# Shortened kernel tail: final RMSNorm statistics, Newton refinement, activation table preload, and output stores split into six pieces

A Trainium2 kernel in raw Bass, reviewed for correctness before it was run.

## The reference

~~~python
import math
import jax, jax.numpy as jnp
from jax import lax
import numpy as np
D_MODEL = 2048
BATCH = 1
SEQ = 256
DEPTH = 1
DEC_BATCH = 8
DEC_SEQ = 8
PAST_LEN = 256
PAGE_SIZE = 128
GLA_HEADS = 4
GLA_DK = 128
GLA_DV = 256
GLA_KW = GLA_HEADS * GLA_DK
GLA_VW = GLA_HEADS * GLA_DV
GLA_RANK = 16
GLA_TAU = 16.0
GLA_CHUNK = 64
FOX_HEADS = 8
FOX_DH = 128
FOX_W = FOX_HEADS * FOX_DH
FOX_BLOCK = 128
D_FF = ((8 * D_MODEL + 3 * 256 - 1) // (3 * 256)) * 256
EPS = 1e-6
IN_SPLITS = (GLA_KW, GLA_KW, GLA_VW, GLA_VW, GLA_RANK, FOX_W, FOX_W, FOX_W, FOX_HEADS, D_MODEL, D_MODEL)
D_IN = 2 * GLA_KW + 2 * GLA_VW + GLA_RANK + 3 * FOX_W + FOX_HEADS + 2 * D_MODEL
kernel_name = 'gla_fox_parallel_hybrid_step'
def rmsnorm(x, g):
    xf = x.astype(jnp.float32)
    y = xf * lax.rsqrt(jnp.mean(xf * xf, axis=-1, keepdims=True) + EPS)
    return (y * g.astype(jnp.float32)).astype(x.dtype)
def branch_inputs(x, g_attn, w_in, w_gla_a2, b_gla_a, b_fox_f):
    B, L = x.shape[0], x.shape[1]
    f32 = jnp.float32
    z = rmsnorm(x, g_attn) @ w_in
    offs = [int(o) for o in np.cumsum(IN_SPLITS)[:-1]]
    gq, gk, gv, gr, ga1, fq, fk, fv, ff, gate_a, gate_b = jnp.split(z, offs, axis=-1)
    heads = lambda t, h, d: t.astype(f32).reshape(B, L, h, d)
    log_a = jax.nn.log_sigmoid((ga1 @ w_gla_a2 + b_gla_a).astype(f32)) / GLA_TAU
    lf = jax.nn.log_sigmoid((ff + b_fox_f).astype(f32))
    return (heads(gq, GLA_HEADS, GLA_DK) * GLA_DK ** -0.5, heads(gk, GLA_HEADS, GLA_DK),
            heads(gv, GLA_HEADS, GLA_DV), gr, heads(log_a, GLA_HEADS, GLA_DK),
            heads(fq, FOX_HEADS, FOX_DH), heads(fk, FOX_HEADS, FOX_DH), heads(fv, FOX_HEADS, FOX_DH),
            lf, gate_a, gate_b)
def gla_chunked(q, k, v, log_a, s0):
    B, L = q.shape[0], q.shape[1]
    C = math.gcd(L, GLA_CHUNK)
    n = L // C
    to_chunks = lambda t: t.reshape(B, n, C, t.shape[2], t.shape[3]).transpose(1, 0, 3, 2, 4)
    causal = jnp.tril(jnp.ones((C, C), dtype=bool))
    def step(S, inp):
        qi, ki, vi, ai = inp
        b = jnp.cumsum(ai, axis=-2)
        q_dec = qi * jnp.exp(b)
        k_inv = ki * jnp.exp(-b)
        attn = jnp.where(causal, jnp.einsum('bhtd,bhsd->bhts', q_dec, k_inv), 0.0)
        o = jnp.einsum('bhtd,bhdv->bhtv', q_dec, S) + jnp.einsum('bhts,bhsv->bhtv', attn, vi)
        k_end = ki * jnp.exp(b[..., -1:, :] - b)
        S = S * jnp.exp(b[..., -1, :])[..., None] + jnp.einsum('bhsd,bhsv->bhdv', k_end, vi)
        return S, o
    S_fin, o = lax.scan(step, s0.astype(jnp.float32), (to_chunks(q), to_chunks(k), to_chunks(v), to_chunks(log_a)))
    o = o.transpose(1, 0, 3, 2, 4).reshape(B, L, q.shape[2], v.shape[3])
    return o, S_fin
def fox_prompt(q, k, v, lf):
    B, S, H, Dh = q.shape
    nb = S // FOX_BLOCK
    c = jnp.cumsum(lf, axis=1)
    cT = c.transpose(0, 2, 1)
    pos = jnp.arange(S)
    qb = q.reshape(B, nb, FOX_BLOCK, H, Dh).transpose(1, 0, 2, 3, 4)
    cb = cT.reshape(B, H, nb, FOX_BLOCK).transpose(2, 0, 1, 3)
    pb = pos.reshape(nb, FOX_BLOCK)
    scale = FOX_DH ** -0.5
    def block(args):
        qi, ci, pi = args
        s = jnp.einsum('bqhd,bkhd->bhqk', qi, k) * scale + (ci[..., None] - cT[:, :, None, :])
        s = jnp.where(pi[:, None] >= pos[None, :], s, -jnp.inf)
        p = jax.nn.softmax(s, axis=-1)
        return jnp.einsum('bhqk,bkhd->bqhd', p, v)
    o = lax.map(block, (qb, cb, pb))
    return o.transpose(1, 0, 2, 3, 4).reshape(B, S, H, Dh)
def fox_sample(q, k, v, lf, k_cache, v_cache, lf_cache, page_table):
    B, T, H, Dh = q.shape
    n_pages = page_table.shape[1]
    scale = FOX_DH ** -0.5
    lf_past = lf_cache[page_table].astype(jnp.float32).reshape(B, n_pages * PAGE_SIZE, H)
    c_past = jnp.cumsum(lf_past, axis=1)
    c_past = c_past - c_past[:, -1:, :]
    cq = jnp.cumsum(lf, axis=1).transpose(0, 2, 1)
    c_pages = c_past.reshape(B, n_pages, PAGE_SIZE, H).transpose(1, 0, 3, 2)
    def page_step(carry, inp):
        m, l, acc = carry
        pt, cp = inp
        kp = k_cache[pt].astype(jnp.float32)
        vp = v_cache[pt].astype(jnp.float32)
        s = jnp.einsum('bthd,bphd->bhtp', q, kp) * scale + (cq[..., None] - cp[:, :, None, :])
        m_new = jnp.maximum(m, s.max(axis=-1))
        corr = jnp.exp(m - m_new)
        p = jnp.exp(s - m_new[..., None])
        return (m_new, l * corr + p.sum(axis=-1), acc * corr[..., None] + jnp.einsum('bhtp,bphd->bhtd', p, vp)), None
    init = (jnp.full((B, H, T), -jnp.inf, jnp.float32), jnp.zeros((B, H, T), jnp.float32),
            jnp.zeros((B, H, T, Dh), jnp.float32))
    (m, l, acc), _ = lax.scan(page_step, init, (page_table.T, c_pages))
    s = jnp.einsum('bthd,bshd->bhts', q, k) * scale + (cq[..., None] - cq[:, :, None, :])
    s = jnp.where(jnp.tril(jnp.ones((T, T), dtype=bool)), s, -jnp.inf)
    m_new = jnp.maximum(m, s.max(axis=-1))
    corr = jnp.exp(m - m_new)
    p = jnp.exp(s - m_new[..., None])
    l = l * corr + p.sum(axis=-1)
    acc = acc * corr[..., None] + jnp.einsum('bhts,bshd->bhtd', p, v)
    return (acc / l[..., None]).transpose(0, 2, 1, 3)
def layer_tail(x, o_gla, gr, o_fox, gate_a, gate_b, g_gla_norm, w_pa, w_pb, w_o, g_ffn, w_gate, w_up, w_down):
    B, L = x.shape[0], x.shape[1]
    o_gla = o_gla * lax.rsqrt(jnp.mean(o_gla * o_gla, axis=-1, keepdims=True) + EPS)
    o_gla = (o_gla.reshape(B, L, GLA_VW) * g_gla_norm.astype(jnp.float32)).astype(x.dtype) * jax.nn.silu(gr)
    o_fox = o_fox.reshape(B, L, FOX_W).astype(x.dtype)
    merged = jax.nn.sigmoid(gate_a) * (o_gla @ w_pa) + jax.nn.sigmoid(gate_b) * (o_fox @ w_pb)
    x = x + merged @ w_o
    h = rmsnorm(x, g_ffn)
    return x + (jax.nn.silu(h @ w_gate) * (h @ w_up)) @ w_down
def setup_inputs(seed: int = 0) -> dict:
    key = jax.random.key(seed)
    ks = jax.random.split(key, 24)
    f32 = jnp.float32
    n_pages = PAST_LEN // PAGE_SIZE
    n_pool = (DEC_BATCH * n_pages * 5) // 4
    nrm = lambda k, shape, scale: jax.random.normal(k, shape, f32) * scale
    gain = lambda k, shape: 1.0 + 0.02 * jax.random.normal(k, shape, f32)
    page_table = jax.random.permutation(ks[6], n_pool)[: DEC_BATCH * n_pages].reshape(DEC_BATCH, n_pages).astype(jnp.int32)
    return {
        'x_prompt': nrm(ks[0], (BATCH, SEQ, D_MODEL), 1.0),
        'x_sample': nrm(ks[1], (DEC_BATCH, DEC_SEQ, D_MODEL), 1.0),
        'cache_k': nrm(ks[2], (DEPTH, n_pool, PAGE_SIZE, FOX_HEADS, FOX_DH), 1.0),
        'cache_v': nrm(ks[3], (DEPTH, n_pool, PAGE_SIZE, FOX_HEADS, FOX_DH), 1.0),
        'cache_lf': jax.nn.log_sigmoid(2.0 + jax.random.normal(ks[4], (DEPTH, n_pool, PAGE_SIZE, FOX_HEADS), f32)),
        'state_gla': nrm(ks[5], (DEPTH, DEC_BATCH, GLA_HEADS, GLA_DK, GLA_DV), 0.5),
        'page_table': page_table,
        'g_attn': gain(ks[7], (DEPTH, D_MODEL)),
        'w_in': nrm(ks[8], (DEPTH, D_MODEL, D_IN), D_MODEL ** -0.5),
        'w_gla_a2': nrm(ks[9], (DEPTH, GLA_RANK, GLA_KW), GLA_RANK ** -0.5),
        'b_gla_a': nrm(ks[10], (DEPTH, GLA_KW), 0.1),
        'b_fox_f': 2.0 + nrm(ks[11], (DEPTH, FOX_HEADS), 0.1),
        'g_gla_norm': gain(ks[12], (DEPTH, GLA_VW)),
        'w_pa': nrm(ks[13], (DEPTH, GLA_VW, D_MODEL), GLA_VW ** -0.5),
        'w_pb': nrm(ks[14], (DEPTH, FOX_W, D_MODEL), FOX_W ** -0.5),
        'w_o': nrm(ks[15], (DEPTH, D_MODEL, D_MODEL), D_MODEL ** -0.5),
        'g_ffn': gain(ks[16], (DEPTH, D_MODEL)),
        'w_gate': nrm(ks[17], (DEPTH, D_MODEL, D_FF), D_MODEL ** -0.5),
        'w_up': nrm(ks[18], (DEPTH, D_MODEL, D_FF), D_MODEL ** -0.5),
        'w_down': nrm(ks[19], (DEPTH, D_FF, D_MODEL), D_FF ** -0.5),
        'g_final': gain(ks[20], (D_MODEL,)),
    }
def reference(x_prompt, x_sample, cache_k, cache_v, cache_lf, state_gla, page_table, g_attn, w_in, w_gla_a2,
              b_gla_a, b_fox_f, g_gla_norm, w_pa, w_pb, w_o, g_ffn, w_gate, w_up, w_down, g_final):
    yp, ys = x_prompt, x_sample
    s_p, s_s, k_p, v_p, lf_p, k_s, v_s, lf_s = ([] for _ in range(8))
    for l in range(DEPTH):
        tail_w = (g_gla_norm[l], w_pa[l], w_pb[l], w_o[l], g_ffn[l], w_gate[l], w_up[l], w_down[l])
        gq, gk, gv, gr, log_a, fq, fk, fv, lf, ga, gb = branch_inputs(yp, g_attn[l], w_in[l], w_gla_a2[l], b_gla_a[l], b_fox_f[l])
        s0 = jnp.zeros((yp.shape[0], GLA_HEADS, GLA_DK, GLA_DV), jnp.float32)
        o_a, s_fin = gla_chunked(gq, gk, gv, log_a, s0)
        o_b = fox_prompt(fq, fk, fv, lf)
        yp = layer_tail(yp, o_a, gr, o_b, ga, gb, *tail_w)
        s_p.append(s_fin)
        k_p.append(fk)
        v_p.append(fv)
        lf_p.append(lf)
        gq, gk, gv, gr, log_a, fq, fk, fv, lf, ga, gb = branch_inputs(ys, g_attn[l], w_in[l], w_gla_a2[l], b_gla_a[l], b_fox_f[l])
        o_a, s_fin = gla_chunked(gq, gk, gv, log_a, state_gla[l])
        o_b = fox_sample(fq, fk, fv, lf, cache_k[l], cache_v[l], cache_lf[l], page_table)
        ys = layer_tail(ys, o_a, gr, o_b, ga, gb, *tail_w)
        s_s.append(s_fin)
        k_s.append(fk)
        v_s.append(fv)
        lf_s.append(lf)
    y_prompt = rmsnorm(yp, g_final)
    y_sample = rmsnorm(ys, g_final)
    return (y_prompt, y_sample, jnp.stack(s_p), jnp.stack(s_s), jnp.stack(k_p), jnp.stack(v_p), jnp.stack(lf_p),
            jnp.stack(k_s), jnp.stack(v_s), jnp.stack(lf_s))
_drawn_inputs = setup_inputs
def setup_inputs(seed=0):
    import zlib
    import numpy as np
    out = dict(_drawn_inputs(seed))
    spreads = {}
    factors = {'g_gla_norm': 8.0, 'g_ffn': 4.158, 'g_final': 8.266, 'cache_lf': 3.441}
    for name, (base, spread) in spreads.items():
        noise = np.random.default_rng([zlib.crc32(name.encode()), seed]).standard_normal(out[name].shape)
        drawn = base * np.exp(spread * noise) if base else spread * noise
        out[name] = __import__('jax').numpy.asarray(drawn.astype(out[name].dtype))
    for name, factor in factors.items():
        out[name] = (out[name] * factor).astype(out[name].dtype)
    return out
~~~

## The kernel before

This version passed the check below.

Parts that the change does not touch are left out, as marked.

~~~python
from contextlib import ExitStack
import numpy as np
import concourse.bass as bass
from concourse import mybir
F32 = mybir.dt.float32
F32R = mybir.dt.float32r
I32 = mybir.dt.int32
I8 = mybir.dt.int8
ALU = mybir.AluOpType
ACT = mybir.ActivationFunctionType
AX = mybir.AxisListType.X
ds = bass.ds
P = 128
EPS = 1e-6
NEVER = -3.0e38
SLOTS = 4
LEAD = 2
UNIT = 8
D, SEQ, NB, NT = 2048, 256, 8, 8
SAMPLE = NB * NT
T = SEQ + SAMPLE
GH, DK, DV = 4, 128, 256
FH, DH = 8, 128
PAGE, PAGES, POOL = 128, 2, 20
RANK = 16
KT = D // P
VT = DV // P
CH = 64
NC = SEQ // CH
CHUNKS, CT = 4, 11
FT = CHUNKS * CT
F = FT * P
GQ = 0
GK = GQ + GH * DK
GV = GK + GH * DK
GR = GV + GH * DV
GA1 = GR + GH * DV
FQ = GA1 + RANK
FK = FQ + FH * DH
FV = FK + FH * DH
FF = FV + FH * DH
GATE_A = FF + FH
GATE_B = GATE_A + D
D_IN = GATE_B + D
TURNS, JOBS = GH, 20
TURN_UNITS = 2 * JOBS
U_PROJECT = 2
U_MERGE = U_PROJECT + TURNS * TURN_UNITS
U_OUT = U_MERGE + 2 * KT
U_FFN = U_OUT + 2 * KT
U_CHUNK = 4 * CT + 2 * KT
UNITS = U_FFN + CHUNKS * U_CHUNK
J_PROJECT = 1
J_MERGE = J_PROJECT + TURNS * JOBS
J_OUT = J_MERGE + 2 * KT
J_FFN = J_OUT + KT
J_CHUNK = 2 * CT + KT
V0, V1, Q, K, R0, R1, FOX, GATES = 0, 1, 2, 3, 4, 5, 6, 12
G_ATTN, G_FFN, G_FINAL, G_GLA, B_GLA, B_FOX = 0, KT, 2 * KT, 3 * KT, 3 * KT + GH * VT, 3 * KT + GH * VT + GH
FOX_AT = (21, 31)
SIGNALS = """
weights_landed_0 weights_landed_1 weights_landed_2 weights_landed_3 pages_landed gains_landed a2_landed lf_past_landed
x_landed_0 x_landed_1 x_landed_2 x_landed_3 x_landed_4 x_landed_5 x_landed_6 x_landed_7
x_back_0 x_back_1 x_back_2 x_back_3 states_landed keys_landed values_landed
state_prompt_stored state_sample_stored kv_stored_0 kv_stored_1 lf_stored y_stored
high_ready low_ready units_multiplied jobs_read vector_steps scalar_steps pool_steps
ones_ready ident_ready constants_ready scan_ready x_high_ready x_low_ready x_squared x_summed x_sum_spread x_mean_ready x_rstd_rough
z_row_ready e_row_ready lf_rows_ready ga1_ready a2_multiplied z_all_ready e_all_ready c_rows_ready c_turned bias_done causal_turned head_rows_ready bias_ready batch_rows_ready
to_end_ready decay_ready gla_turned gla_v_ready gla_attn_ready gla_states_done gla_intra_done gla_sample_done
gla_states_ready gla_states_s_ready gla_o_done gla_inter_done r_ready swish_exp_ready gla_squares gla_sum_ready
gla_sum_spread gla_mean_ready gla_rstd_rough gla_out_ready gla_high_ready gla_low_ready
fox_qk_done fox_v_turned fox_logits_done fox_max_ready fox_tok_copies fox_exp_ready fox_probs_ready
fox_max_s_ready fox_probs_turned fox_probs_t_ready fox_exp_s_ready fox_norm_s_ready fox_probs_s_turned
fox_probs_st_ready fox_spv_done fox_o_s_ready fox_pv_done fox_high_ready fox_out_read
sig_ready merged_ready merged_high_ready merged_low_ready resid_ready square_ready scaled_high_ready scaled_low_ready
sum_ready sum_spread ffn_mean_ready ffn_rstd_rough gate_ready silu_ready hidden_ready hidden_high_ready hidden_low_ready
resid_final y_square_ready y_feat_ready y_sum_ready y_spread y_mean_ready y_rstd_rough
y_ready_0 y_ready_1 y_ready_2 y_ready_3
""".split()
def tiles_of(u):
    if u >= U_FFN:
        s = (u - U_FFN) % U_CHUNK
        if s >= 4 * CT:
            return (6, 5)[(s - 4 * CT) % 2]
    return UNIT
def hybrid_step(nc, xT, cache_kT, cache_v, cache_lf, state_gla, page_table, gains_in, w_gla_a2, w_narrow, w_project,
                w_merge, w_out, w_gate_up, w_down_a, w_down_b, yT, state_prompt, state_sample, kT, vT, lfT):
    with ExitStack() as ctx:
        def sb(name, shape, dt=F32):
            return ctx.enter_context(nc.sbuf_tensor(name, shape, dt))
        raw = sb("weights_raw", [P, SLOTS, UNIT * P])
        high = sb("weights_high", [P, SLOTS, UNIT * P], F32R)
        low = sb("weights_low", [P, SLOTS, UNIT * P], F32R)
        a_high = sb("a_high", [P, KT, T], F32R)
        a_low = sb("a_low", [P, KT, T], F32R)
        b_high = sb("b_high", [P, KT, T], F32R)
        b_low = sb("b_low", [P, KT, T], F32R)
        gates = sb("gates", [P, 2 * KT, T])
        fox_qkv = sb("fox_qkv", [P, 2, 3, T])
        rstd_x = sb("rstd_x", [P, T])
        aux = sb("aux", [P, T])
        area = sb("area", [P, 6656])
        def tile_a(m):
            return 8 * (m // 4) + m % 4
        def tile_b(m):
            return 8 * (m // 4) + 4 + m % 4
        def part(at, *shape, rows=P, start=0):
# ... lines 108 to 113 left out
            return v
        x_raw = gates[:, 0:KT, :]
        decay_all = gates[:, 24:28, :]
        gla_v = gates[0:CH, 28:32, :].rearrange("p a b -> p (a b)").rearrange("p (c v) -> p c v", c=NC + 1)
        squares_x = gates[:, 16:20, :].rearrange("p (c a) b -> p c (a b)", c=2)
        sum_x = gates[:, 20:22, :].rearrange("p a b -> p (a b)")
        mean_x, tmp_x = gates[:, 16, :], gates[:, 17, :]
        z_all, e_all = gates[:, 16:20, :], gates[:, 20:24, :]
        scan_gla = gates[:, 8, :]
        z_row, e_row, lf_rows = (gates[0:FH, 28 + n, :] for n in range(3))
        attn_gla = aux[0:CH, :].rearrange("p (c t) -> p c t", c=NC + 1)
        c_rows = aux[64:64 + FH, :]
# ... lines 126 to 160 left out
        sum_sq = part(320, T)
        rstd = part(640, T)
        rtmp = part(960, T)
        mean = part(1280, T)
        gate_s = part(1600, T)
        silu_g = part(1920, T)
        up_s = part(2240, T)
        hidden = part(2560, T)
        ident = sb("ident", [P, P])
        ones = sb("ones", [P, P])
        causal = sb("causal", [P, P])
        causal_s = sb("causal_s", [P, 2, SAMPLE])
        batch_rows = sb("batch_rows", [P, 2, P], F32R)
        head_rows = sb("head_rows", [P, FH], F32R)
        keep_gla = sb("keep_gla", [CH, 2, CH], I8)
        own_rows = sb("own_rows", [SAMPLE, NB])
        gains = sb("gains", [P, 61])
        pages = sb("pages", [1, NB * PAGES], I32)
        c_tok = sb("c_tok", [P, 4, FH])
        stat = sb("stat", [P, 18])
        psum = ctx.enter_context(nc.psum_tensor("banks", [P, 8, 512], F32))
        def bank(b, a=0, n=512, rows=P):
            return psum[0:rows, b, a:a + n]
        def bank3(b, a, m, n, rows=P):
            return psum[0:rows, b, a:a + m * n].rearrange("p (m n) -> p m n", m=m)
        def four_times(x):
            return x.rearrange("p (a x) -> p a x", a=2).unsqueeze(2).to_broadcast([x.shape[0], 2, 4, 32])
        def by_batch(row):
            return row.rearrange("p (a j t) -> p a j t", a=2, t=NT)
        def sample_rows(b):
            return bank(b, 0, 320).rearrange("p (a j y) -> p a j y", a=2, y=40)[:, :, :, 0:NT]
        on = {name: ctx.enter_context(nc.semaphore(name)) for name in SIGNALS}
        landed = [on[f"weights_landed_{s}"] for s in range(SLOTS)]
        block = ctx.enter_context(nc.Block())
        @block.sync
        def _(sp):
            def load(u, source):
                if u >= SLOTS:
                    sp.wait_ge(on["low_ready"], u - SLOTS + 1)
                sp.dma_start(raw[:, u % SLOTS, 0:tiles_of(u) * P], source).then_inc(landed[u % SLOTS], 16)
            sp.dma_start(pages[:, :], page_table.rearrange("b g -> (b g)").rearrange("(o n) -> o n", o=1)
                         ).then_inc(on["pages_landed"], 16)
            load(0, w_narrow[0])
            for c in range(8):
                sp.dma_start(x_raw[:, 2 * c:2 * c + 2, :], xT[:, 2 * c:2 * c + 2, :]).then_inc(on[f"x_landed_{c}"], 16)
                if c == 0:
                    load(1, w_project[0])
                if c == 3:
                    load(2, w_narrow[1])
                if c == 5:
                    load(3, w_project[1])
            sp.wait_ge(on["pages_landed"], 16)
            page = []
            for n in range(NB * PAGES):
                page.append(ds(sp.value_load(pages[0:1, n:n + 1], min_val=0, max_val=POOL - 1), 1))
                if n == NB:
                    load(SLOTS, w_project[SLOTS - U_PROJECT])
            for i in range(TURNS):
                for s in range(TURN_UNITS):
# ... lines 220 to 222 left out
                    if i == 0 and 6 <= s < 10:
                        for n in range(4 * (s - 6), 4 * (s - 6) + 4):
                            sp.dma_start(lf_past[:, n % PAGES, FH * (n // PAGES):FH * (n // PAGES) + FH], cache_lf[page[n], :, :].rearrange("o k h -> (o k) h")
                                         ).then_inc(on["lf_past_landed"], 16)
                    if s == 5:
                        sp.wait_ge(on["fox_pv_done"], 2 * i)
                        sp.dma_start(states_s, state_gla[:, i, :, :].rearrange("b k v -> k b v")
                                     ).then_inc(on["states_landed"], 16)
                    for j, at in enumerate((22, 30)):
                        if at <= s < at + 2:
                            if s == at and j == 0:
                                sp.wait_ge(on["gla_inter_done"], i + 1)
                                sp.wait_ge(on["state_prompt_stored"], 16 * (i + 1))
                            if s == at and j == 1:
                                sp.wait_ge(on["fox_qk_done"], 2 * i + 1)
                            for n in range(8 * (s - at), 8 * (s - at) + 8):
                                sp.dma_start(keys[:, n, :], cache_kT[page[n], 2 * i + j, :, :].rearrange("o d k -> (o d) k")
                                             ).then_inc(on["keys_landed"], 16)
                    for j, at in enumerate((25, 33)):
                        if at <= s < at + 4:
                            if s == at and j == 0:
                                sp.wait_ge(on["state_sample_stored"], 16 * (i + 1))
                            if s == at and j == 1:
                                sp.wait_ge(on["fox_spv_done"], 2 * i + 1)
                            for n in range(4 * (s - at), 4 * (s - at) + 4):
                                sp.dma_start(values[:, n, :], cache_v[page[n], :, 2 * i + j, :].rearrange("o k d -> (o k) d")
                                             ).then_inc(on["values_landed"], 16)
            for s in range(2 * KT):
                load(U_MERGE + s, w_merge[s])
                if s == 27:
                    sp.wait_ge(on["merged_ready"], 4)
                    sp.dma_start(gates[:, 4:8, :], xT[:, 0:4, :]).then_inc(on["x_back_0"], 16)
                if s == 31:
                    sp.wait_ge(on["merged_ready"], 8)
                    sp.dma_start(gates[:, 12:16, :], xT[:, 4:8, :]).then_inc(on["x_back_1"], 16)
            for s in range(2 * KT):
                load(U_OUT + s, w_out[s])
                if s == 3:
                    sp.wait_ge(on["merged_ready"], 12)
                    sp.dma_start(gates[:, 20:24, :], xT[:, 8:12, :]).then_inc(on["x_back_2"], 16)
                if s == 7:
                    sp.wait_ge(on["merged_ready"], 16)
                    sp.dma_start(gates[:, 28:32, :], xT[:, 12:16, :]).then_inc(on["x_back_3"], 16)
            for c in range(CHUNKS):
                for s in range(4 * CT):
                    load(U_FFN + U_CHUNK * c + s, w_gate_up[4 * CT * c + s])
                for m in range(KT):
                    load(U_FFN + U_CHUNK * c + 4 * CT + 2 * m, w_down_a[KT * c + m])
                    load(U_FFN + U_CHUNK * c + 4 * CT + 2 * m + 1, w_down_b[KT * c + m])
            for g in range(0, 4, 2):
                sp.wait_ge(on[f"y_ready_{g}"], 1)
                sp.dma_start(yT[:, 4 * g:4 * g + 4, :], gates[:, 8 * g + 4:8 * g + 8, :]).then_inc(on["y_stored"], 16)
            sp.wait_ge(on["y_stored"], 64)
        @block.gpsimd
        def _(pool):
            steps = [0]
            def link(instruction):
                steps[0] += 1
                instruction.then_inc(on["pool_steps"], 1)
                pool.wait_ge(on["pool_steps"], steps[0])
            pool.memset(ones[:, :], 1.0).then_inc(on["ones_ready"], 1)
            link(pool.memset(ident[:, :], 0.0))
            pool.affine_select(out=ident[:, :], in_=ident[:, :], compare_op=ALU.not_equal, fill=1.0, base=0,
                               pattern=[[-1, P]], channel_multiplier=1).then_inc(on["ident_ready"], 1)
            link(pool.memset(scan_fox, 1.0))
            link(pool.memset(scan_fox[:, 0:1], 0.0))
            link(pool.memset(scan_fox[:, SEQ:T].rearrange("p (c t) -> p c t", t=NT)[:, :, 0:1], 0.0))
            pool.wait_ge(on["ones_ready"], 1)
            link(pool.affine_select(out=later, in_=ones[:, :], compare_op=ALU.is_gt, fill=0.0, base=0,
                                    pattern=[[-1, P]], channel_multiplier=1))
            link(pool.memset(keep_gla[:, :, :], 1.0))
# ... lines 294 to 296 left out
                link(pool.affine_select(out=keep_gla[:, 1, :], in_=keep_gla[:, 1, :], compare_op=ALU.is_ge,
                                        fill=0.0, base=base, pattern=pattern, channel_multiplier=mult))
            link(pool.memset(own_rows[:, :], 1.0))
            for base, pattern, mult in ((0, [[-NT, NB]], 1), (NT - 1, [[NT, NB]], -1)):
                link(pool.affine_select(out=own_rows[:, :], in_=own_rows[:, :], compare_op=ALU.is_ge,
                                        fill=0.0, base=base, pattern=pattern, channel_multiplier=mult))
            link(pool.memset(minus_head, 0.0))
            link(pool.affine_select(out=minus_head, in_=minus_head, compare_op=ALU.not_equal,
                                    fill=-1.0, base=-64, pattern=[[0, NB], [-1, FH]], channel_multiplier=1))
            link(pool.memset(causal[:, :], 0.0))
            link(pool.affine_select(out=causal[:, :], in_=causal[:, :], compare_op=ALU.is_ge, fill=NEVER,
                                    base=0, pattern=[[-1, P]], channel_multiplier=1))
            link(pool.memset(causal_t, 0.0))
            for base, pattern, mult in ((0, [[-NT, NB], [0, NT]], 1), (NT - 1, [[NT, NB], [0, NT]], -1),
                                        (0, [[1, SAMPLE]], -1)):
                link(pool.affine_select(out=causal_t, in_=causal_t, compare_op=ALU.is_ge,
                                        fill=NEVER, base=base, pattern=pattern, channel_multiplier=mult))
            link(pool.tensor_copy(causal_four.rearrange("p a (r x) -> p a r x", r=4), four_times(causal_t)))
            pool.sem_inc(on["constants_ready"], 1)
            pool.wait_ge(on["x_low_ready"], KT)
            pool.wait_ge(on["x_squared"], KT // 2)
            link(pool.memset(scan_gla, 1.0))
            link(pool.memset(scan_gla[:, 0:SEQ].rearrange("p (c t) -> p c t", t=CH)[:, :, 0:1], 0.0))
            pool.memset(scan_gla[:, SEQ:T].rearrange("p (c t) -> p c t", t=NT)[:, :, 0:1], 0.0
                        ).then_inc(on["scan_ready"], 1)
            pool.wait_ge(on["lf_rows_ready"], 1)
            pool.dma_start(lfT[:, :], lf_rows).then_inc(on["lf_stored"], 16)
            pool.wait_ge(on["scan_ready"], 1)
            for head in range(FH):
                if head:
                    pool.wait_ge(on["fox_qk_done"], head)
                for at in (0, SAMPLE):
                    rows = slice(at, at + SAMPLE)
                    of_batches = ident[rows, rows].rearrange("p (a j h) -> p a j h", a=2, h=FH)[:, :, :, head:head + 1]
                    link(pool.tensor_copy(batch_rows[rows, :, :].rearrange("p a (j x) -> p a j x", j=4),
                                          of_batches.to_broadcast([SAMPLE, 2, 4, 32])))
                pool.sem_inc(on["batch_rows_ready"], 1)
            pool.wait_ge(on["lf_stored"], 16)
            pool.wait_ge(on["state_prompt_stored"], 16 * TURNS)
# ... lines 336 to 339 left out
        def _(act):
# ... lines 341 to 353 left out
            def softplus(e, z, name):
                link(act.activation(e, z, ACT.Abs))
                link(act.activation(e, e, ACT.Exp, scale=-1.0))
                act.activation(e, e, ACT.Ln, bias=1.0).then_inc(on[name], 1)
            def first_turn(s):
                if s == 2:
                    act.wait_ge(on["x_mean_ready"], 1)
                    link(act.activation(rstd_x[:, :], mean_x, ACT.Ln))
                    act.activation(rstd_x[:, :], rstd_x[:, :], ACT.Exp, scale=-0.5).then_inc(on["x_rstd_rough"], 1)
                if s == 3:
                    act.wait_ge(on["z_row_ready"], 1)
# ... lines 365 to 371 left out
            def gla(i, s):
                if s == (5 if i == 0 else 0):
                    act.wait_ge(on["to_end_ready"], i + 1)
                    act.activation(decay, decay_all[:, i, :], ACT.Exp, scale=1.0 / 16).then_inc(on["decay_ready"], 1)
                    act.activation(k_inv, decay_all[:, i, :], ACT.Exp, scale=-1.0 / 16).then_inc(on["decay_ready"], 1)
                    act.activation(k_end_f, k_end_f, ACT.Exp, scale=1.0 / 16).then_inc(on["decay_ready"], 1)
                if s == 10:
                    act.wait_ge(on["gla_turned"], i + 1)
# ... lines 380 to 384 left out
                if s in (11, 12):
                    j = s - 11
                    act.wait_ge(on["r_ready"], 2 * i + j + 1)
                    act.activation(e_r[:, j, :], silu_r[:, j, :], ACT.Exp, scale=-1.0).then_inc(on["swish_exp_ready"], 1)
                if s == 14:
                    act.wait_ge(on["gla_states_ready"], i + 1)
# ... lines 391 to 399 left out
                if s == 18:
                    act.wait_ge(on["gla_mean_ready"], i + 1)
                    link(act.activation(decay, k_end_f, ACT.Ln))
                    act.activation(decay, decay, ACT.Exp, scale=-0.5).then_inc(on["gla_rstd_rough"], 1)
                if s == 20:
                    act.wait_ge(on["gla_out_ready"], i + 1)
                    act.activation(b_high[:, 2 * i:2 * i + 2, :], o_gla, ACT.Copy).then_inc(on["gla_high_ready"], 1)
            def fox(i, j, step):
# ... lines 408 to 426 left out
                if step == 2:
                    act.wait_ge(on["fox_max_ready"], head + 1)
                    act.activation(probs[:, 0:P], probs[:, 0:P], ACT.Exp, bias=stat[:, 6:7], accum_out=stat[:, 8:9]
                                   ).then_inc(on["fox_exp_ready"], 1)
                    act.activation(probs[:, P:3 * P], probs[:, P:3 * P], ACT.Exp, bias=stat[:, 7:8],
                                   accum_out=stat[:, 9:10]).then_inc(on["fox_exp_ready"], 1)
                if step == 3:
# ... lines 434 to 443 left out
            def sigmoid(g, half, read):
                act.wait_ge(on["jobs_read"], read)
                tiles = gates[:, 8 * g + 4 * half:8 * g + 4 * half + 4, :]
                act.activation(tiles, tiles, ACT.Sigmoid).then_inc(on["sig_ready"], 1)
            def merged_high(m):
                act.wait_ge(on["merged_ready"], m + 1)
                act.activation(a_high[:, m, :], gates[:, tile_a(m), :], ACT.Copy).then_inc(on["merged_high_ready"], 1)
            def scaled_high(m):
                act.wait_ge(on["resid_ready"], m + 1)
                act.activation(b_high[:, m, :], gates[:, tile_a(m), :], ACT.Copy, scale=gains[:, G_FFN + m:G_FFN + m + 1]
                               ).then_inc(on["scaled_high_ready"], 1)
                act.activation(square, gates[:, tile_a(m), :], ACT.Square).then_inc(on["square_ready"], 1)
            def y_feature(m):
                act.wait_ge(on["resid_final"], m + 1)
                act.activation(square, gates[:, tile_a(m), :], ACT.Square).then_inc(on["y_square_ready"], 1)
                act.activation(gates[:, tile_b(m), :], gates[:, tile_a(m), :], ACT.Copy,
                               scale=gains[:, G_FINAL + m:G_FINAL + m + 1]).then_inc(on["y_feat_ready"], 1)
            act.preload_act_table_set("natural_log_exp_and_others")
            act.dma_start(gains[:, :], gains_in[:, :]).then_inc(on["gains_landed"], 16)
# ... lines 463 to 465 left out
            for c in range(8):
                act.wait_ge(on[f"x_landed_{c}"], 16)
                for k in (2 * c, 2 * c + 1):
                    act.activation(a_high[:, k, :], x_raw[:, k, :], ACT.Copy, scale=gains[:, G_ATTN + k:G_ATTN + k + 1]
                                   ).then_inc(on["x_high_ready"], 1)
                if c >= 2:
# ... lines 472 to 476 left out
            for i in range(TURNS):
                for s in range(TURN_UNITS):
# ... lines 479 to 481 left out
                    gla(i, s)
                    for j, at in enumerate(FOX_AT):
                        fox(i, j, s - at)
            for s in range(2 * KT):
# ... lines 486 to 497 left out
                    scaled_high(s // 2 - 1)
            for c in range(CHUNKS):
                final = c == CHUNKS - 1
                for s in range(U_CHUNK):
                    prepare(U_FFN + U_CHUNK * c + s + LEAD)
                    if c == 0 and s == 0:
                        scaled_high(KT - 1)
                    if c == 0 and s == 2:
                        act.wait_ge(on["ffn_mean_ready"], 1)
                        link(act.activation(rstd, mean, ACT.Ln))
                        act.activation(rstd, rstd, ACT.Exp, scale=-0.5).then_inc(on["ffn_rstd_rough"], 1)
                    if s < 4 * CT and s % 4 == 2:
                        act.wait_ge(on["gate_ready"], c * CT + s // 4 + 1)
                        act.activation(silu_g, gate_s, ACT.Silu).then_inc(on["silu_ready"], 1)
                    if 4 <= s <= 4 * CT and s % 4 == 0:
                        f = s // 4 - 1
                        act.wait_ge(on["hidden_ready"], c * CT + f + 1)
                        act.activation(a_high[:, f, :], hidden, ACT.Copy).then_inc(on["hidden_high_ready"], 1)
                    if final and s >= 4 * CT + 2 and s % 2 == 0:
                        y_feature((s - 4 * CT) // 2 - 1)
            y_feature(KT - 1)
            act.wait_ge(on["y_mean_ready"], 1)
            link(act.activation(rstd, mean, ACT.Ln))
            act.activation(rstd, rstd, ACT.Exp, scale=-0.5).then_inc(on["y_rstd_rough"], 1)
            for g in range(1, 4, 2):
                act.wait_ge(on[f"y_ready_{g}"], 1)
                act.dma_start(yT[:, 4 * g:4 * g + 4, :], gates[:, 8 * g + 4:8 * g + 8, :]).then_inc(on["y_stored"], 16)
        @block.vector
        def _(dve):
            steps = [0]
            def link(instruction):
                steps[0] += 1
                instruction.then_inc(on["vector_steps"], 1)
                dve.wait_ge(on["vector_steps"], steps[0])
            def prepare(u):
                if u >= UNITS:
                    return
                dve.wait_ge(on["high_ready"], u + 1)
                n = tiles_of(u) * P
                dve.tensor_tensor(low[:, u % SLOTS, 0:n], raw[:, u % SLOTS, 0:n], high[:, u % SLOTS, 0:n].bitcast(F32),
                                  ALU.subtract).then_inc(on["low_ready"], 1)
            def refine(y, x, t):
                link(dve.tensor_tensor(t, x, y, ALU.mult))
                link(dve.tensor_tensor(t, t, y, ALU.mult))
                link(dve.tensor_scalar(t, t, -0.5, 1.5, ALU.mult, ALU.add))
# ... lines 543 to 545 left out
            def job_read(i, k):
# ... lines 547 to 556 left out
                elif k in (R0, R1):
                    link(dve.tensor_tensor(silu_r[:, k - R0, :], out, rstd_x[:, :], ALU.mult))
                    dve.sem_inc(on["r_ready"], 1)
                    dve.sem_inc(on["jobs_read"], 1)
                    return
                elif k < GATES:
# ... lines 563 to 570 left out
                else:
                    last = dve.tensor_tensor(gates[:, 8 * i + k - GATES, :], out, rstd_x[:, :], ALU.mult)
                last.then_inc(on["jobs_read"], 1)
            def first_turn(s):
                if s == 2:
                    dve.wait_ge(on["x_sum_spread"], 1)
                    link(dve.tensor_scalar(mean_x, bank(7, 0, T), 1.0 / D, EPS, ALU.mult, ALU.add))
                    dve.sem_inc(on["x_mean_ready"], 1)
                    dve.wait_ge(on["x_rstd_rough"], 1)
                    refine(rstd_x[:, :], mean_x, tmp_x)
                    dve.wait_ge(on["units_multiplied"], 3)
                    dve.tensor_tensor(ga1, psum[32:32 + RANK, 6, 0:T], rstd_x[32:32 + RANK, :], ALU.mult
                                      ).then_inc(on["ga1_ready"], 1)
                    link(dve.tensor_tensor(z_row, bank(6, 0, T, FH), rstd_x[0:FH, :], ALU.mult))
                    dve.sem_inc(on["jobs_read"], 1)
                    link(dve.tensor_scalar(z_row, z_row, gains[0:FH, B_FOX:B_FOX + 1], None, ALU.add))
                    dve.sem_inc(on["z_row_ready"], 1)
                if s == 4:
                    for h in range(GH):
# ... lines 590 to 594 left out
                    link(dve.scalar_tensor_tensor(out=lf_rows, in0=z_row, scalar=0.0, in1=e_row, op0=ALU.min, op1=ALU.subtract))
                    dve.sem_inc(on["lf_rows_ready"], 1)
                    dve.wait_ge(on["constants_ready"], 1)
                    link(dve.tensor_tensor_scan(c_rows, scan_fox, lf_rows, 0.0, ALU.mult, ALU.add))
# ... lines 599 to 787 left out
            def hidden_low(c, f):
                dve.wait_ge(on["hidden_high_ready"], c * CT + f + 1)
                dve.tensor_tensor(a_low[:, f, :], hidden, a_high[:, f, :].bitcast(F32), ALU.subtract
                                  ).then_inc(on["hidden_low_ready"], 1)
            def down_read(c, m, final):
                dve.wait_ge(on["units_multiplied"], U_FFN + U_CHUNK * c + 4 * CT + 2 * m + 2)
                a = gates[:, tile_a(m), :]
# ... lines 795 to 798 left out
            def y_sum(m):
                dve.wait_ge(on["y_square_ready"], m + 1)
                link(dve.tensor_tensor(sum_sq, sum_sq, square, ALU.add))
            dve.memset(stat[:, :], 1.0)
# ... lines 803 to 805 left out
            for c in range(8):
# ... lines 807 to 812 left out
                if c == 1:
                    link(dve.tensor_tensor(sum_x, squares_x[:, 0, :], squares_x[:, 1, :], ALU.add))
                    dve.sem_inc(on["x_summed"], 1)
                if c > 1:
                    link(dve.tensor_tensor(sum_x, sum_x, squares_x[:, c % 2, :], ALU.add))
                    dve.sem_inc(on["x_summed"], 1)
                if c in (0, 3, 4):
                    prepare(1 + (0, 3, 4).index(c))
            for i in range(TURNS):
                for s in range(TURN_UNITS):
# ... lines 823 to 831 left out
                    gla(i, s)
                    for j, at in enumerate(FOX_AT):
                        fox(i, j, s - at)
            for s in range(2 * KT):
# ... lines 836 to 855 left out
            for c in range(CHUNKS):
                final = c == CHUNKS - 1
                for s in range(U_CHUNK):
                    prepare(U_FFN + U_CHUNK * c + s + LEAD)
                    if s == 0 and c == 0:
                        out_read(KT - 1)
                        scaled_low(KT - 1)
                        dve.sem_inc(on["sum_ready"], 1)
                    if s == 0 and c > 0:
                        down_read(c - 1, KT - 1, False)
                    if s == 2 and c == 0:
                        dve.wait_ge(on["sum_spread"], 1)
                        link(dve.tensor_scalar(mean, bank(2, 0, T), 1.0 / D, EPS, ALU.mult, ALU.add))
                        dve.sem_inc(on["ffn_mean_ready"], 1)
                        dve.wait_ge(on["ffn_rstd_rough"], 1)
                        refine(rstd, mean, rtmp)
                        link(dve.memset(sum_sq, 0.0))
                    if s < 4 * CT and s % 4 == 2:
                        f = s // 4
                        dve.wait_ge(on["units_multiplied"], U_FFN + U_CHUNK * c + 4 * f + 2)
                        link(dve.tensor_tensor(gate_s, bank((J_FFN + J_CHUNK * c + 2 * f) % 2, 0, T), rstd, ALU.mult))
                        dve.sem_inc(on["jobs_read"], 1)
                        dve.sem_inc(on["gate_ready"], 1)
                    if 4 <= s <= 4 * CT and s % 4 == 0:
                        f = s // 4 - 1
                        dve.wait_ge(on["units_multiplied"], U_FFN + U_CHUNK * c + 4 * f + 4)
                        link(dve.tensor_tensor(up_s, bank((J_FFN + J_CHUNK * c + 2 * f + 1) % 2, 0, T), rstd, ALU.mult))
                        dve.sem_inc(on["jobs_read"], 1)
                        dve.wait_ge(on["silu_ready"], c * CT + f + 1)
                        link(dve.tensor_tensor(hidden, silu_g, up_s, ALU.mult))
                        dve.sem_inc(on["hidden_ready"], 1)
                        if f == CT - 1:
                            hidden_low(c, f)
                    if 5 <= s < 4 * CT and s % 4 == 1:
                        hidden_low(c, s // 4 - 1)
                    if s >= 4 * CT + 2 and s % 2 == 0:
                        down_read(c, (s - 4 * CT) // 2 - 1, final)
                    if final and s >= 4 * CT + 3 and s % 2 == 1:
                        y_sum((s - 4 * CT - 3) // 2)
            dve.sem_inc(on["y_sum_ready"], 1)
            down_read(CHUNKS - 1, KT - 1, True)
            dve.wait_ge(on["y_spread"], 1)
            link(dve.tensor_scalar(mean, bank(2, 0, T), 1.0 / D, EPS, ALU.mult, ALU.add))
            dve.sem_inc(on["y_mean_ready"], 1)
            dve.wait_ge(on["y_rstd_rough"], 1)
            refine(rstd, mean, rtmp)
            dve.wait_ge(on["y_feat_ready"], KT)
            for g in range(4):
                y = gates[:, 8 * g + 4:8 * g + 8, :]
                dve.tensor_tensor(y, y, rstd.unsqueeze(1).to_broadcast([P, 4, T]), ALU.mult).then_inc(on[f"y_ready_{g}"], 1)
        @block.tensor
        def _(pe):
            def multiply(u, k0, x_high, x_low, b, first, last, ready=None, between=None):
                pe.wait_ge(on["low_ready"], u + 1)
                tiles = tiles_of(u)
                for n in range(tiles):
                    k = k0 + n
                    if ready:
                        ready(k)
                    w_high = high[:, u % SLOTS, n * P:(n + 1) * P]
                    w_low = low[:, u % SLOTS, n * P:(n + 1) * P]
                    pe.matmul(bank(b, 0, T), w_high, x_high[:, k, :], start=first and n == 0, stop=False, skip_group_check=True)
                    pe.matmul(bank(b, 0, T), w_high, x_low[:, k, :], start=False, stop=False, skip_group_check=True)
                    done = pe.matmul(bank(b, 0, T), w_low, x_high[:, k, :], start=False, stop=last and n == tiles - 1,
                                     skip_group_check=True)
                    if n == tiles - 1:
                        done.then_inc(on["units_multiplied"], 1)
                    if between:
# ... lines 924 to 1168 left out
            for c in range(CHUNKS):
# ... lines 1170 to 1177 left out
                for m in range(KT):
# ... lines 1179 to 1182 left out
                    multiply(u + 1, 6, a_high, a_low, job % 2, False, True, ready=hidden_ready if m == 0 else None)
            pe.wait_ge(on["y_sum_ready"], 1)
            add(bank(2, 0, T), ones[:, :], sum_sq, start=True)
            pe.wait_ge(on["y_square_ready"], KT)
            add(bank(2, 0, T), ones[:, :], square, stop=True).then_inc(on["y_spread"], 1)
def _units(w, columns):
    out = []
# ... lines 1190 to 1236 left out
def kernel(**inputs):
# ... lines 1238 to 1241 left out
    args = [nc.dram_tensor(name, a.shape, mybir.dt.from_np(a.dtype), kind="ExternalInput").ap() for name, a in arrays.items()]
    for n, shape in enumerate([(P, KT, T), (GH, DK, DV), (NB, GH, DK, DV), (FH, DH, T), (FH, DH, T), (FH, T)]):
        args.append(nc.dram_tensor(f"out_{n}", shape, F32, kind="ExternalOutput").ap())
# ... lines 1245 to 1258 left out
~~~

## The change

The change cuts the serial latency after the last matmul. ScalarE takes the logarithm straight from the spread sum of squares in PSUM, with the 1/D scale and EPS bias folded into the activation, while VectorE forms the mean needed for the refinement. The Ln/Exp table set is loaded ahead of time during the last down-projection. One Newton step is fused into three VectorE instructions, and the output is scaled and stored in six pieces of growing size so that the first stores start earlier.

~~~diff
--- before.py
+++ after.py
@@ -57,8 +57,9 @@
 J_CHUNK = 2 * CT + KT
 V0, V1, Q, K, R0, R1, FOX, GATES = 0, 1, 2, 3, 4, 5, 6, 12
 G_ATTN, G_FFN, G_FINAL, G_GLA, B_GLA, B_FOX = 0, KT, 2 * KT, 3 * KT, 3 * KT + GH * VT, 3 * KT + GH * VT + GH
 FOX_AT = (21, 31)
+Y_PIECES = ((0, 1), (1, 1), (2, 2), (4, 4), (8, 4), (12, 4))
 SIGNALS = """
 weights_landed_0 weights_landed_1 weights_landed_2 weights_landed_3 pages_landed gains_landed a2_landed lf_past_landed
 x_landed_0 x_landed_1 x_landed_2 x_landed_3 x_landed_4 x_landed_5 x_landed_6 x_landed_7
 x_back_0 x_back_1 x_back_2 x_back_3 states_landed keys_landed values_landed
@@ -73,10 +74,10 @@
 fox_max_s_ready fox_probs_turned fox_probs_t_ready fox_exp_s_ready fox_norm_s_ready fox_probs_s_turned
 fox_probs_st_ready fox_spv_done fox_o_s_ready fox_pv_done fox_high_ready fox_out_read
 sig_ready merged_ready merged_high_ready merged_low_ready resid_ready square_ready scaled_high_ready scaled_low_ready
 sum_ready sum_spread ffn_mean_ready ffn_rstd_rough gate_ready silu_ready hidden_ready hidden_high_ready hidden_low_ready
-resid_final y_square_ready y_feat_ready y_sum_ready y_spread y_mean_ready y_rstd_rough
-y_ready_0 y_ready_1 y_ready_2 y_ready_3
+resid_final y_square_ready y_feat_ready y_sum_ready y_spread eps_ready y_rstd_rough
+y_ready_0 y_ready_1 y_ready_2 y_ready_3 y_ready_4 y_ready_5
 """.split()
 def tiles_of(u):
     if u >= U_FFN:
         s = (u - U_FFN) % U_CHUNK
@@ -177,8 +178,9 @@
         gains = sb("gains", [P, 61])
         pages = sb("pages", [1, NB * PAGES], I32)
         c_tok = sb("c_tok", [P, 4, FH])
         stat = sb("stat", [P, 18])
+        eps = sb("eps", [P, 1])
         psum = ctx.enter_context(nc.psum_tensor("banks", [P, 8, 512], F32))
         def bank(b, a=0, n=512, rows=P):
             return psum[0:rows, b, a:a + n]
         def bank3(b, a, m, n, rows=P):
@@ -268,12 +270,13 @@
                     load(U_FFN + U_CHUNK * c + s, w_gate_up[4 * CT * c + s])
                 for m in range(KT):
                     load(U_FFN + U_CHUNK * c + 4 * CT + 2 * m, w_down_a[KT * c + m])
                     load(U_FFN + U_CHUNK * c + 4 * CT + 2 * m + 1, w_down_b[KT * c + m])
-            for g in range(0, 4, 2):
+            for g in range(0, len(Y_PIECES), 2):
+                m, n = Y_PIECES[g]
                 sp.wait_ge(on[f"y_ready_{g}"], 1)
-                sp.dma_start(yT[:, 4 * g:4 * g + 4, :], gates[:, 8 * g + 4:8 * g + 8, :]).then_inc(on["y_stored"], 16)
-            sp.wait_ge(on["y_stored"], 64)
+                sp.dma_start(yT[:, m:m + n, :], gates[:, tile_b(m):tile_b(m) + n, :]).then_inc(on["y_stored"], 16)
+            sp.wait_ge(on["y_stored"], 16 * len(Y_PIECES))
         @block.gpsimd
         def _(pool):
             steps = [0]
             def link(instruction):
@@ -311,8 +314,9 @@
                                         (0, [[1, SAMPLE]], -1)):
                 link(pool.affine_select(out=causal_t, in_=causal_t, compare_op=ALU.is_ge,
                                         fill=NEVER, base=base, pattern=pattern, channel_multiplier=mult))
             link(pool.tensor_copy(causal_four.rearrange("p a (r x) -> p a r x", r=4), four_times(causal_t)))
+            pool.memset(eps[:, :], EPS).then_inc(on["eps_ready"], 1)
             pool.sem_inc(on["constants_ready"], 1)
             pool.wait_ge(on["x_low_ready"], KT)
             pool.wait_ge(on["x_squared"], KT // 2)
             link(pool.memset(scan_gla, 1.0))
@@ -512,17 +516,21 @@
                     if 4 <= s <= 4 * CT and s % 4 == 0:
                         f = s // 4 - 1
                         act.wait_ge(on["hidden_ready"], c * CT + f + 1)
                         act.activation(a_high[:, f, :], hidden, ACT.Copy).then_inc(on["hidden_high_ready"], 1)
+                    if final and s == 4 * CT + 1:
+                        act.preload_act_table_set("natural_log_exp_and_others")
                     if final and s >= 4 * CT + 2 and s % 2 == 0:
                         y_feature((s - 4 * CT) // 2 - 1)
             y_feature(KT - 1)
-            act.wait_ge(on["y_mean_ready"], 1)
-            link(act.activation(rstd, mean, ACT.Ln))
+            act.wait_ge(on["y_spread"], 1)
+            act.wait_ge(on["eps_ready"], 1)
+            link(act.activation(rstd, bank(2, 0, T), ACT.Ln, scale=1.0 / D, bias=eps[:, :]))
             act.activation(rstd, rstd, ACT.Exp, scale=-0.5).then_inc(on["y_rstd_rough"], 1)
-            for g in range(1, 4, 2):
+            for g in range(1, len(Y_PIECES), 2):
+                m, n = Y_PIECES[g]
                 act.wait_ge(on[f"y_ready_{g}"], 1)
-                act.dma_start(yT[:, 4 * g:4 * g + 4, :], gates[:, 8 * g + 4:8 * g + 8, :]).then_inc(on["y_stored"], 16)
+                act.dma_start(yT[:, m:m + n, :], gates[:, tile_b(m):tile_b(m) + n, :]).then_inc(on["y_stored"], 16)
         @block.vector
         def _(dve):
             steps = [0]
             def link(instruction):
@@ -895,15 +903,16 @@
             dve.sem_inc(on["y_sum_ready"], 1)
             down_read(CHUNKS - 1, KT - 1, True)
             dve.wait_ge(on["y_spread"], 1)
             link(dve.tensor_scalar(mean, bank(2, 0, T), 1.0 / D, EPS, ALU.mult, ALU.add))
-            dve.sem_inc(on["y_mean_ready"], 1)
             dve.wait_ge(on["y_rstd_rough"], 1)
-            refine(rstd, mean, rtmp)
+            link(dve.tensor_tensor(rtmp, mean, rstd, ALU.mult))
+            link(dve.scalar_tensor_tensor(out=rtmp, in0=rtmp, scalar=-0.5, in1=rstd, op0=ALU.mult, op1=ALU.mult))
+            link(dve.scalar_tensor_tensor(out=rstd, in0=rtmp, scalar=1.5, in1=rstd, op0=ALU.add, op1=ALU.mult))
             dve.wait_ge(on["y_feat_ready"], KT)
-            for g in range(4):
-                y = gates[:, 8 * g + 4:8 * g + 8, :]
-                dve.tensor_tensor(y, y, rstd.unsqueeze(1).to_broadcast([P, 4, T]), ALU.mult).then_inc(on[f"y_ready_{g}"], 1)
+            for g, (m, n) in enumerate(Y_PIECES):
+                y = gates[:, tile_b(m):tile_b(m) + n, :]
+                dve.tensor_tensor(y, y, rstd.unsqueeze(1).to_broadcast([P, n, T]), ALU.mult).then_inc(on[f"y_ready_{g}"], 1)
         @block.tensor
         def _(pe):
             def multiply(u, k0, x_high, x_low, b, first, last, ready=None, between=None):
                 pe.wait_ge(on["low_ready"], u + 1)
~~~

## The check

The check is the build for the chip, then a run in the instruction-level simulator with its race detector on. The run must end, and the outputs must be finite and agree with the reference within bounds. The ways it can end:

A. it passes
B. a data race: two accesses to the same memory (SBUF, PSUM or DRAM) that nothing orders, a PSUM bank conflict among them
C. a semaphore race: a wait that different increments can meet, or an increment or clear that is not ordered with a wait and can change what the wait sees
D. deadlock or hang: instructions wait on each other for ever, whether the build finds the cycle, the simulator stops, or the run times out
E. NaN or inf turns up in an output or on the way
F. wrong values: finite, but they differ from the reference by more than the check allows
G. a read of memory that was never written or still holds another tile's data, or an access out of bounds
H. the build refuses the kernel: no space, an operand or instruction that the hardware rules do not allow, or a check of the builder such as low-precision accumulation
I. the chip stops the program with an error

## The review, before the run

**PSUM bank 2 (least trusted).** PE closes the sum with `add(bank(2, 0, T), ones[:, :], square, stop=True).then_inc(on["y_spread"], 1)`.

- Before, only VectorE read that bank. It wrote `mean` and raised `y_mean_ready`, and ScalarE then read `mean` from SBUF.
- Now both engines wait for `y_spread >= 1`. VectorE runs `dve.tensor_scalar(mean, bank(2, 0, T), ...)`. ScalarE runs `act.activation(rstd, bank(2, 0, T), ACT.Ln, ...)`.
- `eps_ready` was raised near the start of the kernel, so it delays nothing.
- The next edge between the two engines is `y_rstd_rough`. VectorE waits for it only after its own read, so it does not order that read against ScalarE's.
- Both reads cover 128 partitions × 320 columns of one bank, meaning all four quadrants. They are released by the same increment, so they overlap.

There is no data hazard, because both are reads. The Trainium skill's "PSUM — Partial Sum Buffer" says, however, that two different engines on one bank and quadrant collide even when both only read. A detector with that bank rule reports this pair; one that needs a write in the pair does not. No line of code closes this.

**`rstd` rewritten by ScalarE.** Its last older readers are the VectorE `gate_s` and `up_s` products, all linked. VectorE then raises `y_sum_ready`, PE waits for it before producing `y_spread`, and ScalarE waits for `y_spread`. Losing `y_mean_ready` therefore opens no write-after-read race. Ln to Exp is ordered by `link`, and Exp to refinement by `y_rstd_rough`.

**`mean`, `rtmp`.** In the tail only VectorE touches them. ScalarE's earlier read of `mean` was closed by `ffn_rstd_rough`.

**`eps`.** Pool writes it once with `.then_inc(on["eps_ready"], 1)`, and ScalarE waits. It is a [P,1] bias, is never reused, and is initialised on all partitions.

**`square`, `sum_sq`.** The order of `y_sum` and `y_feature` is unchanged. PE still waits for `y_square_ready` at KT.

**Output pieces.**
- `Y_PIECES` covers 1+1+2+4+4+4 = 16 tiles.
- `tile_b` gives starts 4, 5, 6, 12, 20 and 28. No piece crosses a group of four, so each slice is contiguous in `gates` and matches `yT[:, m:m + n, :]`.
- The broadcast shape `[P, n, T]` matches every piece.

**Store semaphores.** SP stores pieces 0, 2 and 4, and ScalarE stores 1, 3 and 5. Each `y_ready_g` exists and gets one increment. `y_stored` reaches 6 × 16 = 96, which equals `16 * len(Y_PIECES)`. No wait lacks a producer and no cycle appears. `y_mean_ready` loses its signal, its increment and its wait together.

**Numerics.** The three instructions give t = m·y, t = −0.5·t·y, y = (t+1.5)·y. That is the same Newton step. The Ln argument sum/D + EPS equals `mean` up to rounding.

**Table preload.** It sits at `s == 4 * CT + 1`, after the last Silu (s = 4·CT − 2). Only Copy and Square precede Ln and Exp. The prologue already preloads this set.

**SBUF space.** The allocations shown sum to about 212,668 bytes per partition before and 212,672 after. The Trainium skill's "SBUF — State Buffer" gives about 208 KiB usable, or 212,992 bytes. With 32-byte padding the new total is about 212,736, which still fits. A 128-byte granularity would overflow, and builder constants would narrow the margin further. This is a small but real risk.

**Semaphore count.** The net change is two more, to 132, below the 256 on the core, of which some are reserved.

Chances: A 39, B 48, C 1, D 1, E 1, F 2, G 1, H 6, I 1.

Forecast: B

## The result

The version failed with a data race.

~~~text
PsumBankConflict: PSUM bank conflict (core 0): Activation READ(banks) and the earlier DVE READ(banks) both use PSUM bank 2, partitions 0-31, and nothing orders them: the earlier instruction is DVE instruction #1340 and engine Activation is only synchronized with DVE instructions through #1339. Two engines may not access one 2048-byte PSUM bank within the same 32-partition quadrant at the same time, reads included and whether or not their bytes overlap (here partitions 0-127 on DVE and 0-127 on Activation): the bank is one single-ported RAM per partition and the hardware does not arbitrate. On trn2 the NEFF runs to completion and NRT reports TRAINIUM_NC_ERROR_TYPE_PSUM_COLLISION (NRT_EXEC_COMPLETED_WITH_ERR, code 1004), a colliding read can return corrupted data and a colliding Activation or DVE write is mostly dropped; measured for every pairing of a PE write, an Activation read or write and a DVE read or write in one block, clean across quadrants and across banks. Order the two with a semaphore wait, or put them on different banks. (neuron-cc's scheduler fences such pairs, in a pass concourse does not run; Tile serializes the accesses to each PSUM bank.)
Prior Instruction I-8313 : DVE TensorScalarPtr wait:S[y_spread]>=1 out=[dt.float32@area_set+1280:[[6656, 128], [1, 320]]] in=[dt.float32@banks_set+1024:[[4096, 128], [1, 320]], 0.00048828125, 0.000001] op0=AluOpType.mult reverse0=False op1=AluOpType.add reverse1=False apply_transpose=False is_tensor_scalar_addr=False is_scalar_tensor_tensor=False is_tensor_tensor_scan=False negate_second_output=False  update:S[vector_steps]++1
Current Instruction I-4994 : ACT Activation wait:S[eps_ready]>=1 out=[dt.float32@area_set+640:[[6656, 128], [1, 320]]] in=[dt.float32@banks_set+1024:[[4096, 128], [1, 320]], dt.float32@eps_set:[[1, 128], [1, 1]], 0.00048828125, 0] func=ActivationFunctionType.Ln  update:S[scalar_steps]++1
~~~

## The repair

A later version passed the same check. Against the failing version:

~~~diff
--- before.py
+++ after.py
@@ -69,19 +69,19 @@
 z_row_ready e_row_ready lf_rows_ready ga1_ready a2_multiplied z_all_ready e_all_ready c_rows_ready c_turned bias_done causal_turned head_rows_ready bias_ready batch_rows_ready
 to_end_ready decay_ready gla_turned gla_v_ready gla_attn_ready gla_states_done gla_intra_done gla_sample_done
 gla_states_ready gla_states_s_ready gla_o_done gla_inter_done r_ready swish_exp_ready gla_squares gla_sum_ready
 gla_sum_spread gla_mean_ready gla_rstd_rough gla_out_ready gla_high_ready gla_low_ready
 fox_qk_done fox_v_turned fox_logits_done fox_max_ready fox_tok_copies fox_exp_ready fox_probs_ready
 fox_max_s_ready fox_probs_turned fox_probs_t_ready fox_exp_s_ready fox_norm_s_ready fox_probs_s_turned
 fox_probs_st_ready fox_spv_done fox_o_s_ready fox_pv_done fox_high_ready fox_out_read
 sig_ready merged_ready merged_high_ready merged_low_ready resid_ready square_ready scaled_high_ready scaled_low_ready
 sum_ready sum_spread ffn_mean_ready ffn_rstd_rough gate_ready silu_ready hidden_ready hidden_high_ready hidden_low_ready
-resid_final y_square_ready y_feat_ready y_sum_ready y_spread eps_ready y_rstd_rough
+resid_final y_square_ready y_feat_ready y_sum_ready y_spread eps_ready y_sum_read y_rstd_rough
 y_ready_0 y_ready_1 y_ready_2 y_ready_3 y_ready_4 y_ready_5
 """.split()
 def tiles_of(u):
     if u >= U_FFN:
         s = (u - U_FFN) % U_CHUNK
         if s >= 4 * CT:
             return (6, 5)[(s - 4 * CT) % 2]
     return UNIT
 def hybrid_step(nc, xT, cache_kT, cache_v, cache_lf, state_gla, page_table, gains_in, w_gla_a2, w_narrow, w_project,
@@ -518,19 +518,20 @@
                         act.wait_ge(on["hidden_ready"], c * CT + f + 1)
                         act.activation(a_high[:, f, :], hidden, ACT.Copy).then_inc(on["hidden_high_ready"], 1)
                     if final and s == 4 * CT + 1:
                         act.preload_act_table_set("natural_log_exp_and_others")
                     if final and s >= 4 * CT + 2 and s % 2 == 0:
                         y_feature((s - 4 * CT) // 2 - 1)
             y_feature(KT - 1)
             act.wait_ge(on["y_spread"], 1)
             act.wait_ge(on["eps_ready"], 1)
-            link(act.activation(rstd, bank(2, 0, T), ACT.Ln, scale=1.0 / D, bias=eps[:, :]))
+            act.activation(rstd, bank(2, 0, T), ACT.Ln, scale=1.0 / D, bias=eps[:, :]).then_inc(on["y_sum_read"], 1)
+            act.wait_ge(on["y_sum_read"], 1)
             act.activation(rstd, rstd, ACT.Exp, scale=-0.5).then_inc(on["y_rstd_rough"], 1)
             for g in range(1, len(Y_PIECES), 2):
                 m, n = Y_PIECES[g]
                 act.wait_ge(on[f"y_ready_{g}"], 1)
                 act.dma_start(yT[:, m:m + n, :], gates[:, tile_b(m):tile_b(m) + n, :]).then_inc(on["y_stored"], 16)
         @block.vector
         def _(dve):
             steps = [0]
             def link(instruction):
@@ -896,19 +897,19 @@
                             hidden_low(c, f)
                     if 5 <= s < 4 * CT and s % 4 == 1:
                         hidden_low(c, s // 4 - 1)
                     if s >= 4 * CT + 2 and s % 2 == 0:
                         down_read(c, (s - 4 * CT) // 2 - 1, final)
                     if final and s >= 4 * CT + 3 and s % 2 == 1:
                         y_sum((s - 4 * CT - 3) // 2)
             dve.sem_inc(on["y_sum_ready"], 1)
             down_read(CHUNKS - 1, KT - 1, True)
-            dve.wait_ge(on["y_spread"], 1)
+            dve.wait_ge(on["y_sum_read"], 1)
             link(dve.tensor_scalar(mean, bank(2, 0, T), 1.0 / D, EPS, ALU.mult, ALU.add))
             dve.wait_ge(on["y_rstd_rough"], 1)
             link(dve.tensor_tensor(rtmp, mean, rstd, ALU.mult))
             link(dve.scalar_tensor_tensor(out=rtmp, in0=rtmp, scalar=-0.5, in1=rstd, op0=ALU.mult, op1=ALU.mult))
             link(dve.scalar_tensor_tensor(out=rstd, in0=rtmp, scalar=1.5, in1=rstd, op0=ALU.add, op1=ALU.mult))
             dve.wait_ge(on["y_feat_ready"], KT)
             for g, (m, n) in enumerate(Y_PIECES):
                 y = gates[:, tile_b(m):tile_b(m) + n, :]
                 dve.tensor_tensor(y, y, rstd.unsqueeze(1).to_broadcast([P, n, T]), ALU.mult).then_inc(on[f"y_ready_{g}"], 1)
~~~

## Which parts matter

Each of these was run through the same check:

- only the part of the repair at lines 78 to 78 (from `resid_final y_square_ready y_feat_ready y_sum_ready y_spread eps_ready`) of the failing version: failed with a data race, as before
- the repair without its part at lines 527 to 527 (from `link(act.activation(rstd, bank(2, 0, T), ACT.Ln, scale=1.0 / D, bias=e`) of the failing version: deadlocked ("DeadlockException: Deadlock detected! / simulate(): machine quiescent with 6 timeline(s) still parked — deadlock: /   core 0 I-21946: parked on SemWait { wait: SyncWait { sync_type: semaphore, id: 97, ant_name: Some("barrier_Pool_Activation_PE_DVE_SP_release"), wait_mode: sem_ge_imm, wait_value: Some(1), wait_reg: None }, receive_overhead_ns: 12 }")
- the repair without its part at lines 905 to 905 (from `dve.wait_ge(on["y_spread"], 1)`) of the failing version: failed with a data race, as before

## Why

**The fault.** In the old tail only VectorE read PSUM bank 2. It wrote `mean`, raised `y_mean_ready`, and ScalarE took the logarithm of `mean` from SBUF. The change removes that hand-over and makes ScalarE read the bank itself:

`act.wait_ge(on["y_spread"], 1)`
`link(act.activation(rstd, bank(2, 0, T), ACT.Ln, scale=1.0 / D, bias=eps[:, :]))`

VectorE kept its own read, because the Newton step still needs `mean`:

`dve.wait_ge(on["y_spread"], 1)`
`link(dve.tensor_scalar(mean, bank(2, 0, T), 1.0 / D, EPS, ALU.mult, ALU.add))`

Both engines are thus released by the one increment PE puts on `y_spread`. The other wait in front of the Ln, `eps_ready`, comes from Pool and carries nothing about this VectorE read. The next edge between the two engines is `y_rstd_rough`. VectorE waits for it after its own read, and ScalarE raises it after its Ln, so it orders neither read against the other.

The tool message matches. The earlier instruction is a DVE TensorScalarPtr waiting on `y_spread`, reading `banks_set+1024`, with constants 0.00048828125 (1/2048) and 0.000001. The later one is the ScalarE Ln on the same address. Offset 1024 is 2 × 512 fp32 elements, the start of bank 2. Both patterns cover 128 partitions by 320 columns. ScalarE is "only synchronized with DVE instructions through #1339", one short of the read at #1340. The pair is two reads; the checker counts it because the bank and quadrant are shared.

**The repair.** The Ln now raises `y_sum_read` on completion, and VectorE waits for that in place of `y_spread`. VectorE's read therefore starts after ScalarE's has finished. The matmul result is still ordered before VectorE's read, because ScalarE waited for `y_spread` before the Ln. This is a real ordering, so it cures the fault. The line `act.wait_ge(on["y_sum_read"], 1)` replaces what `link` did, keeping Exp behind Ln on ScalarE.

The runs of parts decide which lines count:

- The signal name alone, at line 78, fails with the race as before. It only declares the semaphore.
- Without the ScalarE part at line 527, the run deadlocks. Nothing raises `y_sum_read` there. VectorE stands at its wait after the last `down_read`. The statements behind that wait, which raise the `y_ready_*` signals, are never reached. SP waits for `y_ready_0` after its last load, and ScalarE waits for `y_ready_1` after its Exp. The tool reports six parked timelines and prints one of them, an instruction parked on a barrier release.
- Without the VectorE wait at line 905, the race is as before. Raising the signal does not order VectorE's read if VectorE does not wait for it.

The ScalarE increment and the VectorE wait are thus both needed, with the name as their declaration. Leaving out only the name was not run.

The eps tile, the table preload, the three-instruction Newton step, the six output pieces and the new `y_stored` total are unchanged in the version that passes, so none of them by itself caused the failure.

**Not settled.** The message reports missing order. It does not show that the two reads overlapped in simulated time. The VectorE line whose signal gives ScalarE its knowledge of DVE through #1339 is not printed; the last `down_read` feeding `y_feature(KT - 1)` is a likely source.

## On a chip

It could do harm: the Trainium skill's "PSUM — Partial Sum Buffer" reports that a ScalarE read together with a VectorE read of one bank and quadrant raised the collision error on every measured execute in which the two streams were made to overlap, and that colliding readers mostly get wrong data. The tool message says the same for trn2, with status 1004. Whether these two reads would meet in time in this kernel was not measured, but nothing in the failing code keeps them apart.

## The review in hindsight

The review was right in letter and in cause. The deciding step was the sentence on `y_rstd_rough`: "VectorE waits for it only after its own read, so it does not order that read against ScalarE's." Together with the check that both engines wait for the same `y_spread` increment, that leaves no edge, which is what the message states.

Two small weaknesses remain. It wrote "They are released by the same increment, so they overlap", which is more than the code shows. A common release with no other edge between the two reads shows missing order, and that alone was enough for the detector. It also held back with "one that needs a write in the pair does not" and left 39 for a pass, although the page it cited counts reads against reads as a collision and the check names a PSUM bank conflict under B.

The worry about SBUF space was closed by the run, which reached the simulator. The lines it marked safe, on the output pieces, the store count and the Newton step, stand unchanged in the version that passes.

## What to carry to other kernels

When a second engine is made to read a PSUM bank directly instead of an SBUF copy, look for an edge between the two readers as well as one from the matmul to each. Two engines reading one bank in the same 32-partition quadrant conflict unless something orders the reads, and a wait on the same producer signal does not order them. When adding the ordering signal, put the increment on the first reader and the wait in front of the second: here the signal without the wait left the race, and the wait without the signal deadlocked.
